# A change to a kernel

A Trainium2 kernel in Tile. Each change is traced through the code before it is run; then its result is given, and at the end why.

## The inputs

From the reference program:

~~~python
D_MODEL = 1024
BATCH = 1
SEQ = 512
DEPTH = 1
D_PLE = 256
HEAD_DIM = 64
ROPE_DIM = HEAD_DIM // 4
ROPE_THETA = 500000.0
N_HEADS_A = 8
N_HEADS_B = 8
WIDTH_A = N_HEADS_A * HEAD_DIM
WIDTH_B = N_HEADS_B * HEAD_DIM
N_IDX_HEADS = 8
IDX_DIM = 64
TOPK_MAX = 256
Q_BLOCK = 128
EPS = 1e-6
NEG = -1e30
SPLITS = (WIDTH_A, HEAD_DIM, HEAD_DIM, WIDTH_A,
          N_IDX_HEADS * IDX_DIM, IDX_DIM, N_IDX_HEADS,
          WIDTH_B, WIDTH_B, WIDTH_B, N_HEADS_B, WIDTH_B)
D_IN = sum(SPLITS)
ROPE_THETA_2 = 10000.0
BLOCK = 128
SWA_HEADS = 8
SWA_KV_HEADS = 2
SWA_GROUP = SWA_HEADS // SWA_KV_HEADS
WINDOW = 128
MLA_HEADS = 8
MLA_NOPE_DIM = 64
MLA_ROPE_DIM = 32
MLA_V_DIM = 64
MLA_QK_DIM = MLA_NOPE_DIM + MLA_ROPE_DIM
Q_LORA_RANK = 384
KV_LORA_RANK = 256
D_FF = -(-8 * D_MODEL // (3 * 256)) * 256
IN_WIDTH = int(sum(IN_SIZES))
IN_OFFSETS = [int(v) for v in np.cumsum(IN_SIZES)[:-1]]
_drawn_inputs = setup_inputs
def setup_inputs(seed=0):
    out = dict(first_inputs(seed))
    for name, value in second_inputs(seed + 1).items():
        if name != "x":
            out[name + "_2"] = value
    return out
def setup_inputs(seed=0):
    import zlib
    import numpy as np
    out = dict(_drawn_inputs(seed))
    spreads = {}
    factors = {'g_post': 4.427,
     'g_ple': 4.707,
     'mix_norm_g_2': 8.0,
     'swa_sinks_2': 182.463,
     'q_norm_g_2': 8.0,
     'kv_norm_g_2': 8.0,
     'ffn_norm_g_2': 5.708,
     'final_norm_g_2': 23.931}
    for name, (base, spread) in spreads.items():
        noise = np.random.default_rng([zlib.crc32(name.encode()), seed]).standard_normal(out[name].shape)
        drawn = base * np.exp(spread * noise) if base else spread * noise
        out[name] = __import__('jax').numpy.asarray(drawn.astype(out[name].dtype))
    for name, factor in factors.items():
        out[name] = (out[name] * factor).astype(out[name].dtype)
    return out
~~~

## The kernel

This version passes the check below. Parts that the changes do not touch are left out, as marked.

~~~python
import itertools
from contextlib import ExitStack, contextmanager
import numpy as np
import concourse.bass as bass
import concourse.tile as tile
from concourse import mybir
from concourse._compat import with_exitstack
from concourse.masks import make_identity
F32 = mybir.dt.float32
FR = mybir.dt.float32r
AF = mybir.ActivationFunctionType
OP = mybir.AluOpType
PSUM = bass.MemoryType.PSUM
S = 512
D = 1024
NB = 4
# ... lines 17 to 22 left out
def two_blocks_kernel(
# ... lines 24 to 27 left out
    w_ukv_2, w_o_swa_2, w_o_mla_2, w_out_2, ffn_norm_g_2, w_gate_2, w_up_2, w_down_2,
    final_norm_g_2, rope_tab, out,
):
    nc = tc.nc
    pool = ctx.enter_context(tc.tile_pool(name="sb", bufs=1))
    psum = ctx.enter_context(tc.tile_pool(name="ps", bufs=1, space=PSUM))
    def unit(name, tag, shape=None, dt=FR):
        return pool.tile(shape or [128, 8, 512], dt, name=name, tag=tag)
    def q4(name, shape=None, dt=F32):
        return pool.tile(shape or [128, 1024], dt, name=name, tag="q4", bufs=2)
    def p2(name, shape=None, dt=F32):
        return pool.tile(shape or [128, 512], dt, name=name, tag="p2", bufs=6)
    def att_tile():
        return pool.tile([128, 512], F32, name="att", tag="att", bufs=1)
    def small(name, n=1, bufs=6):
        return pool.tile([128, n], F32, name=name, tag=f"s{n}_{bufs}", bufs=bufs)
    def mm_bank():
        return psum.tile([128, 512], F32, name="mm", tag="mm", bufs=3)
    def t_bank(name="T"):
        return psum.tile([128, 4, 128], F32, name=name, tag="T", bufs=2)
    def s_bank(name="S"):
        return psum.tile([128, 512], F32, name=name, tag="S", bufs=2)
    def av_bank(name="AV"):
        return psum.tile([128, 512], F32, name=name, tag="AV", bufs=1)
    def blk(i):
        return slice(i * 128, (i + 1) * 128)
# ... lines 54 to 60 left out
    PGO, Q2O = "all", "wait"
    AHEAD = 2
    LATE = {"mla": 3, "pg1": 16, "q2": 8, "o21": 10}
# ... lines 64 to 67 left out
    ident = pool.tile([128, 128], F32, name="ident", tag="ident")
    make_identity(nc, ident)
# ... lines 70 to 75 left out
    ropes = {0: pool.tile([128, NB, 16], F32, name="rope0", tag="rope")}
    xs = unit("xs", "U3", [128, NB, 1024], F32)
    xv = x.rearrange("(b p) d -> p b d", p=128)
    def g_bcast(g, n=1024):
        t = q4("gb")
        nc.sync.dma_start(t[:, :n], bass.AP(tensor=g.tensor, offset=g.offset, ap=[[0, 128], [1, n]]))
        return t
    specs = {
# ... lines 84 to 103 left out
        "e1": ([(w_ple, 512, 512, 0)], 2),
        "pg0": ([(w_ple_gate, 0, 512, 0)], 8),
        "pg1": ([(w_ple_gate, 512, 512, 0)], 8),
        "q2": ([(w_in_2, 0, 512, 0)], 8),
        "kv2": ([(w_in_2, 512, 256, 0)], 8),
        "ql": ([(w_in_2, 768, 384, 0)], 8),
        "kvl": ([(w_in_2, 1152, 288, 0)], 8),
        "ga0": ([(w_in_2, 1440, 512, 0)], 8),
        "ga1": ([(w_in_2, 1952, 512, 0)], 8),
        "gb0": ([(w_in_2, 2464, 512, 0)], 8),
        "gb1": ([(w_in_2, 2976, 512, 0)], 8),
        "uq0": ([(w_uq_2, 0, 192, 0)], 3),
        "ukv0": ([(w_ukv_2, 0, 256, 0)], 2),
        "os0": ([(w_o_swa_2, 0, 256, 0)], 4),
        "uq1": ([(w_uq_2, 192, 192, 0)], 3),
        "ukv1": ([(w_ukv_2, 256, 256, 0)], 2),
        "os1": ([(w_o_swa_2, 256, 256, 0)], 4),
        "uq2": ([(w_uq_2, 384, 192, 0)], 3),
        "ukv2": ([(w_ukv_2, 512, 256, 0)], 2),
        "os2": ([(w_o_swa_2, 512, 256, 0)], 4),
        "uq3": ([(w_uq_2, 576, 192, 0)], 3),
        "ukv3": ([(w_ukv_2, 768, 256, 0)], 2),
        "os3": ([(w_o_swa_2, 768, 256, 0)], 4),
        "om0": ([(w_o_mla_2, 0, 512, 0)], 4),
        "om1": ([(w_o_mla_2, 512, 512, 0)], 4),
# ... lines 129 to 152 stand in the diff
                nc.sync.dma_start(
                    raw[:, :, at:at + n],
                    w[k0 * 128:(k0 + nk) * 128, c0:c0 + n].rearrange("(k p) c -> p k c", p=128))
            raws.append(raw)
    def convert_to(i):
        while len(ws) <= min(i, len(stream) - 1):
# ... lines 159 to 164 stand in the diff
            for js in [slice(j, min(nk, j + cut)) for j in range(0, nk, cut)]:
                nc.scalar.copy(hi[:, js], raw[:, js])
                mark[0] = nc.vector.tensor_sub(lo[:, js], raw[:, js], hi[:, js].bitcast(F32)).ins
            ws.append((hi, lo))
    def used(i):
        spent.add(i)
# ... lines 171 to 177 stand in the diff
        with tc.issue_after(mark[0]):
            side.pop(0)()
    late, done, ordered_ = [], set(), [False]
    def tick(n=1):
        for e in late:
            e[0] -= n
        due = [e for e in late if e[0] <= 0]
        late[:] = [e for e in late if e[0] > 0]
        for e in due:
            e[1]()
    def product(name, act, evac, tok, order="mid", parts=4, ready=None):
        pieces, nkc = specs[name]
        ncols = sum(q[2] for q in pieces)
        f0 = first_of[name]
        step = 1024 // ncols
        ng = -(-nkc // step)
        if order == "mid":
            blocks = [[g] for g in range(ng)]
        elif order == "head":
            blocks = [list(range(min(2, ng)))] + [[g] for g in range(2, ng)]
        elif order == "tail":
            blocks = [[g] for g in range(ng - min(2, ng))] + [list(range(ng - min(2, ng), ng))]
        else:
            blocks = [list(range(ng))]
        seq = []
        for b in blocks:
            kcs = [kc for g in b for kc in range(g * step, min(nkc, g * step + step))]
            seq += [(t, 0, S, kc) for t in range(parts) for kc in kcs]
        if ready:
            seq = [(t, 0, S, kc) for kc in range(nkc) for t in range(parts)]
        if order == "wait":
            cut = min(nkc, 2 * step)
            seq = ([(t, 0, S, kc) for t in range(FIRST) for kc in range(cut)]
                   + [(t, 0, S, kc) for t in range(FIRST) for kc in range(cut, nkc)]
                   + [(t, 0, S, kc) for t in range(FIRST, parts) for kc in range(nkc)])
        if order == "half":
            cut = min(nkc, 2 * step)
            seq = ([(t, 0, S // 2, kc) for t in range(parts) for kc in range(cut)]
                   + [(t, 0, S // 2, kc) for t in range(parts) for kc in range(cut, nkc)]
                   + [(t, S // 2, S // 2, kc) for t in range(parts) for kc in range(nkc)])
        end_of = {kc // step: i for i, (_, _, _, kc) in enumerate(seq)}
        ps = {}
        for i, (t, n0, nn, kc) in enumerate(seq):
            while ready and not ready(kc):
                yield 0
            if t not in ps:
                spare = t == 3 and (ready or order != "all" or ordered_[0] and not fine[0])
                ps[t] = s_bank("mm") if spare else mm_bank()
            g, j = divmod(kc, step)
            convert_to(f0 + g)
            wh, wl = ws[f0 + g]
            ah, al = act(kc)
            if tok:
                o = ps[t][:, :ncols]
                ops = [(ah[:, blk(t)], wh[:, j]), (ah[:, blk(t)], wl[:, j]), (al[:, blk(t)], wh[:, j])]
            else:
                c = slice(t * 128, (t + 1) * 128)
# ... lines 235 to 237 left out
            last = kc == nkc - 1 and n0 + nn == S
            for k, (x_, m) in enumerate(ops):
                nc.tensor.matmul(o, x_, m, start=kc == 0 and k == 0 and n0 == 0, stop=last and k == 2)
            if end_of[g] == i:
                used(f0 + g)
            if last:
                rest = evac(t, ps[t][:, :ncols] if tok else ps[t])
                if rest and ordered_[0]:
                    late.append([LATE[name] if name in LATE else LATE["mla"], rest])
                elif rest:
                    rest()
            yield ncols / 512 if tok else nn / 512
            tick(ncols / 512 if tok else nn / 512)
        late.append([max([e[0] for e in late], default=0), lambda: done.add(name)])
        tick(0)
    def run(gen, every=0):
        for i, _ in enumerate(gen):
            if every and side and i % every == every - 1:
                side_task()
        tick(1e9)
    @contextmanager
    def ordered():
        ordered_[0] = True
        with tc.manual_schedule(engines={mybir.EngineType.PE}):
            yield
            tick(1e9)
        ordered_[0] = False
    def weave(a, b, share=1.0):
        owed, price = {a: 0.0, b: 0.0}, {a: 1.0, b: share}
        while owed:
            for g in sorted(owed, key=owed.get):
# ... lines 269 to 272 left out
                if c:
                    owed[g] += c * price[g]
                    yield c
                    break
            else:
                yield 0
    def taker(*gens):
        g = itertools.chain(*gens)
        owed = [0.0]
        def take(n):
            owed[0] += n
            while owed[0] > 0:
                c = next(g, None)
                if not c:
                    tick(1e9)
# ... lines 288 to 292 left out
    def interleave(steps, take, every=0):
        fine[0] = True
        end = max(t + p[1] + p[2] for t, (_, p) in enumerate(steps))
        with ordered():
            for t in range(end + 1):
                per, _, _, fr = steps[min(t, len(steps) - 1)][1]
# ... lines 299 to 304 left out
                for u, (st, p) in enumerate(steps):
                    if u + p[1] + p[2] == t:
                        st.values()
                for u, (st, p) in enumerate(steps):
# ... lines 309 to 317 left out
    def pair_act(hh, hl):
        return lambda kc: (hh[:, kc, :], hl[:, kc, :])
    def split(hi, lo, src, scale=None):
        if scale is None:
            nc.scalar.copy(hi, src)
            nc.vector.tensor_sub(lo, src, hi.bitcast(F32))
        else:
            nc.scalar.activation(hi, src, AF.Copy, scale=scale)
            nc.vector.scalar_tensor_tensor(lo, src, scale, hi.bitcast(F32), op0=OP.mult, op1=OP.subtract)
    def rstd(ss, n, f=1.0):
        v = small("var")
        nc.gpsimd.tensor_scalar(v, ss, f / n, EPS, op0=OP.mult, op1=OP.add)
        r = small("rstd")
        nc.gpsimd.tensor_tensor(r, v, mhalf, op=OP.pow)
        return r
    def rstd2(ss, n, f=1.0):
        v = small("var")
        nc.gpsimd.tensor_scalar(v, ss[:, 0:1], 1.0 / n, EPS / (f * f), op0=OP.mult, op1=OP.add)
        nc.gpsimd.tensor_scalar(v, ss[:, 1:2], 1.0 / n, v, op0=OP.mult, op1=OP.add)
        r = small("rstd")
        nc.gpsimd.tensor_tensor(r, v, mhalf, op=OP.pow)
        return r
    def sum_sq(src, ss, n=512):
        j = p2("junk")
        nc.scalar.activation(j[:, :n], src, AF.Square, accum_out=ss)
    def to_T(src, n, hh, hl, tb):
        for c in range(0, n, 4):
            m = min(4, n - c)
            T = t_bank()
            for i in range(m):
                nc.tensor.transpose(T[:, i, :], src[:, blk(c + i)], ident)
            split(hh[:, c:c + m, blk(tb)], hl[:, c:c + m, blk(tb)], T[:, :m, :])
    def norm_T(xt, gb, hh, hl, tb):
        xn = q4("xn")
        ss = small("ss")
        nc.scalar.activation(xn, xt, AF.Square, accum_out=ss)
        r = rstd(ss, D)
        nc.vector.scalar_tensor_tensor(xn, xt, r, gb, op0=OP.mult, op1=OP.mult)
        return lambda: to_T(xn, 8, hh, hl, tb)
    def rope_into(dst, src, c0, half, tb, heads, tmp=None):
        rope = ropes[0 if c0 == 0 else 1]
        c = c0 if c0 == 0 else c0 - 16
        cos = rope[:, tb, c:c + half][:, None, :].to_broadcast([128, heads, half])
        sin = rope[:, tb, c + half:c + 2 * half][:, None, :].to_broadcast([128, heads, half])
        n = heads * half
        t = p2("ropet", [128, 512]) if tmp is None else tmp
        a = [t[:, i * n:(i + 1) * n].rearrange("p (h d) -> p h d", d=half) for i in range(2)]
        nc.vector.tensor_mul(a[0], src[:, :, half:2 * half], sin)
        nc.vector.tensor_mul(a[1], src[:, :, 0:half], sin)
        nc.vector.tensor_mul(dst[:, :, 0:half], src[:, :, 0:half], cos)
        nc.vector.tensor_mul(dst[:, :, half:2 * half], src[:, :, half:2 * half], cos)
        nc.vector.tensor_sub(dst[:, :, 0:half], dst[:, :, 0:half], a[0])
        nc.vector.tensor_add(dst[:, :, half:2 * half], dst[:, :, half:2 * half], a[1])
    def q_stack(qs, T, tb, scale=None):
        for o in range(2):
            a, b = (slice(0, 64), slice(64, 128)) if o == 0 else (slice(64, 128), slice(0, 64))
            q_half(qs[a, o::2, blk(tb)], qs[b, o::2, blk(tb)], T[a], scale)
    def q_half(hi, lo, src, scale):
        if scale is None:
            nc.scalar.copy(hi, src)
        else:
            nc.scalar.activation(hi, src, AF.Copy, scale=scale)
        nc.vector.scalar_tensor_tensor(lo, src, 1.0 if scale is None else scale, hi.bitcast(F32),
                                       op0=OP.mult, op1=OP.subtract)
    def softmax_step(Sb, n, mask, sink=None, cq=None):
        P = p2("P")
        nm = small("nm")
        mark[0] = nc.vector.tensor_tensor_reduce(P[:, :n], Sb[:, :n], mask, op0=OP.add, op1=OP.min, scale=1.0,
                                                 scalar=3e38 if sink is None else sink[0], accum_out=nm).ins
        bias = nm
        if cq is not None:
            bias = small("bias")
            nc.gpsimd.tensor_scalar(bias, nm, cq, cq, op0=OP.subtract, op1=OP.add)
        rs = small("rs")
        nc.scalar.activation(P[:, :n], P[:, :n], AF.Exp, bias=bias, scale=-1.0, accum_out=rs)
        if sink is not None:
            es = small("es")
# ... lines 395 to 403 left out
    class Step:
        def __init__(self, scores, turn, values):
            self.scores, self.turn, self.values = scores, turn, values
    class Head:
        def __init__(self, h, qk, v, pair, mask_of, soft, keys, groups, pt_tiles, value_plan, needs=frozenset()):
            self.needs = needs
            self.h, self.qk, self.v, self.pair = h, qk, v, pair
            self.P, self.pt, self.av = {}, {}, None
            self.steps = []
            for qb in range(NB):
                self.steps.append(Step(
                    lambda take, qb=qb: self.do_scores(take, qb, keys(qb), mask_of, soft),
                    lambda qb=qb: self.do_turn(qb, keys(qb), groups, pt_tiles),
                    lambda qb=qb: self.do_values(qb, groups, value_plan)))
# ... lines 418 to 424 left out
        def do_turn(self, qb, keys, groups, pt_tiles):
# ... lines 426 to 428 left out
            ph, pl, place = self.pt[g]
            P = self.P.pop(qb)
            T = t_bank()
# ... lines 432 to 435 left out
        def do_values(self, qb, groups, value_plan):
# ... lines 437 to 441 left out
            ph, pl, _ = self.pt.pop(g)
# ... lines 443 to 450 left out
    class Pair:
        def __init__(self, then):
            self.then, self.att = then, None
# ... lines 454 to 476 left out
    def window_tiles(g):
        ph, pl = q4("ph", [128, 4, 256], FR), q4("pl", [128, 4, 256], FR)
        def place(qb, T):
            k0 = max(0, qb - 1)
            return [(lambda t, kb=kb: t[:, kb, blk(qb - kb)], T[:, kb - k0, :]) for kb in range(k0, qb + 1)]
# ... lines 482 to 489 left out
    def silu_gate(dst, ps):
        th = p2("th")
        nc.scalar.activation(th, ps, AF.Tanh, scale=0.5)
        nc.vector.scalar_tensor_tensor(dst, th, 1.0, ps, op0=OP.add, op1=OP.mult)
    hh, hl = unit("hh", "U0"), unit("hl", "U1")
    ss0 = pool.tile([128, 2], F32, name="ss0", tag="ss0")
    halves = [slice(0, 512), slice(512, 1024)]
    fine[0] = True
    for tb in range(NB):
# ... lines 499 to 507 left out
    for i, c in enumerate(halves):
        xn = p2("xn")
        nc.vector.scalar_tensor_tensor(xn, xs[:, 0, c], r, gb[:, c], op0=OP.mult, op1=OP.mult)
        to_T(xn, 4, hh[:, 4 * i:4 * i + 4], hl[:, 4 * i:4 * i + 4], 0)
    for tb in range(1, NB):
# ... lines 513 to 519 left out
    nc.sync.dma_start(bfb, bass.AP(tensor=b_forget.tensor, offset=b_forget.offset, ap=[[0, 128], [1, 8]]))
    def ev_misc(tb, ps):
# ... lines 522 to 528 left out
        T = t_bank()
# ... lines 530 to 538 left out
    def ev_rope_q(qs, scale):
        def f(tb, ps):
# ... lines 541 to 545 left out
            T = t_bank()
# ... lines 547 to 559 left out
    ft = p2("lf")
# ... lines 561 to 579 left out
    for tb in range(1, NB):
# ... lines 581 to 589 left out
    T = t_bank()
    for tb in range(NB):
# ... lines 592 to 621 left out
    def ev_gate(au):
        def f(c, ps):
            th = p2("th")
# ... lines 625 to 699 left out
    for pi in range(4):
        pair = Pair(lambda att, pi=pi: half_gated(att, aa, pi))
        for h in (2 * pi, 2 * pi + 1):
            steps += causal_head(
                h, lambda Sb, qb, k0, n, h=h: qk_shared(qa, kik[1], h, Sb, qb, k0, n), lambda kb: va[:, kb, :], pair,
# ... lines 705 to 721 left out
    xr = unit("xr", "U5", [128, NB, 1024], F32)
    for tb in range(NB):
        nc.sync.dma_start(xr[:, tb, :], xv[:, tb, :])
    ssq = pool.tile([128, NB, 2], F32, name="ssq", tag="ssq")
    x2h, x2l = unit("x2h", "U0"), unit("x2l", "U1")
    pst = unit("pst", "U4", [128, NB, 256], F32)
    nc.sync.dma_start(pst, p.rearrange("(b p) d -> p b d", p=128))
    pT = [pool.tile([128, 2, 512], FR, name="pT", tag=f"V{i}") for i in range(2)]
    for tb in range(NB):
        to_T(pst[:, tb, :], 2, pT[0], pT[1], tb)
    gb = g_bcast(g_post)
    def ev_out(nh):
        def f(tb, ps):
            nc.vector.tensor_mul(ob[:, tb, 512 * nh:512 * nh + 512], ps, gb[:, 512 * nh:512 * nh + 512])
            sum_sq(ps, ssq[:, tb, nh:nh + 1])
            if nh == 1:
                nc.vector.scalar_tensor_tensor(xr[:, tb, :], ob[:, tb, :], rstd2(ssq[:, tb, :], D), xr[:, tb, :],
                                               op0=OP.mult, op1=OP.add)
                to_T(xr[:, tb, :], 8, x2h, x2l, tb)
        return f
    run(product("out0", pair_act(mh, ml), ev_out(0), True))
    run(product("out1", pair_act(mh, ml), ev_out(1), True, "tail"))
    eb = unit("eb", "U4", [128, NB, 1024], F32)
    def ev_e(nh):
        def f(tb, ps):
            nc.scalar.copy(eb[:, tb, 512 * nh:512 * nh + 512], ps)
        return f
    for nh in range(2):
        run(product(f"e{nh}", lambda kc: (pT[0][:, kc, :], pT[1][:, kc, :]), ev_e(nh), True))
    gs = unit("gs", "U2", [128, 4, 1024], F32)
    for i, g in enumerate((g_ple, mix_norm_g_2)):
        nc.sync.dma_start(gs[:, i, :], bass.AP(tensor=g.tensor, offset=g.offset, ap=[[0, 128], [1, 1024]]))
    gple, gmix = gs[:, 0, :], gs[:, 1, :]
    h2h, h2l = unit("h2h", "U3"), unit("h2l", "U6")
    ssg = pool.tile([128, NB, 2], F32, name="ssg", tag="ssg")
    x3d = tc.dram_tile([S, D], F32, name="x3d")
    x3v = x3d.rearrange("(b p) d -> p b d", p=128)
    def ev_pg(nh):
        def f(tb, ps):
            th = p2("th")
            nc.scalar.activation(th, ps, AF.Tanh, scale=0.5)
            e = eb[:, tb, 512 * nh:512 * nh + 512]
            nc.vector.scalar_tensor_tensor(e, th, 1.0, e, op0=OP.add, op1=OP.mult)
            sum_sq(e, ssg[:, tb, nh:nh + 1])
            eg = [eb[:, tb, 0:512], p2("eg") if nh else eb[:, tb, 0:512]]
            nc.gpsimd.tensor_mul(eg[nh], e, gple[:, 512 * nh:512 * nh + 512])
            if nh == 1:
                r = rstd2(ssg[:, tb, :], D, 0.5)
                for i in range(2):
                    xx = xr[:, tb, 512 * i:512 * i + 512]
                    nc.vector.scalar_tensor_tensor(xx, eg[i], r, xx, op0=OP.mult, op1=OP.add)
                nc.sync.dma_start(x3v[:, tb, :], xr[:, tb, :])
                return norm_T(xr[:, tb, :], gmix, h2h, h2l, tb)
        return f
    X2 = pair_act(x2h, x2l)
    run(product("pg0", X2, ev_pg(0), True, "head"))
    H2 = pair_act(h2h, h2l)
    ropes[1] = pool.tile([128, NB, 96], F32, name="rope1", tag="ct")
# ... lines 780 to 788 left out
    q2 = unit("q2", "U0")
    k2 = [pool.tile([128, 2, 512], FR, name="k2", tag=f"V{i}") for i in range(2)]
    v2 = [pool.tile([128, NB, 2, 64], FR, name="v2", tag=f"V{2 + i}") for i in range(2)]
    sk = pool.tile([128, 2, 8], F32, name="sk", tag="sk")
    nc.sync.dma_start(sk[:, 0, :], bass.AP(tensor=swa_sinks_2.tensor, offset=swa_sinks_2.offset,
                                           ap=[[0, 128], [1, 8]]))
    nc.vector.tensor_scalar(sk[:, 1, :], sk[:, 0, :], -1.0, None, op0=OP.mult)
    def ev_q2(tb, ps):
        st = p2("qst")
        rope_into(st.rearrange("p (h d) -> p h d", d=64), ps.rearrange("p (h d) -> p h d", d=64), 16, 32, tb, 8)
        def f():
            T = t_bank()
            for i in range(4):
                nc.tensor.transpose(T[:, i, :], st[:, blk(i)], ident)
            q_stack(q2, T, tb, -0.125)
        return f
    def ev_kv2(tb, ps):
        st = p2("kst", [128, 2, 2, 64])
        rope_into(st[:, :, 0, :], ps[:, 0:128].rearrange("p (h d) -> p h d", d=64), 16, 32, tb, 2)
        nc.vector.tensor_copy(st[:, :, 1, :], st[:, :, 0, :])
        T = t_bank()
        for i in range(2):
            nc.tensor.transpose(T[:, i, :], st[:, i].rearrange("p a d -> p (a d)"), ident)
        for i in range(2):
            split(k2[i][:, 0, blk(tb)], k2[i][:, 1, blk(tb)], T[:, i, :])
            nc.scalar.copy(v2[i][:, tb, 0, :], ps[:, 128 + 64 * i:192 + 64 * i])
            nc.vector.tensor_sub(v2[i][:, tb, 1, :], ps[:, 128 + 64 * i:192 + 64 * i], v2[i][:, tb, 0, :].bitcast(F32))
    with ordered():
        for _ in itertools.chain(product("pg1", X2, ev_pg(1), True, PGO), product("q2", H2, ev_q2, True, Q2O)):
            pass
    run(product("kv2", H2, ev_kv2, True))
    gq, gkv = p2("gq"), p2("gkv")
    for t, g, n in ((gq, q_norm_g_2, 384), (gkv, kv_norm_g_2, 256)):
        nc.sync.dma_start(t[:, :n], bass.AP(tensor=g.tensor, offset=g.offset, ap=[[0, 128], [1, n]]))
    cq = unit("cq", "U4")
    ckl = pool.tile([128, 2, 512], FR, name="ckl", tag="idx")
    def lat_norm(ps, n, g, hh_, hl_, tb):
        st = p2("lat")
        ss = small("ss")
        nc.scalar.activation(st[:, :n], ps, AF.Square, accum_out=ss)
        r = rstd(ss, n)
        nc.vector.scalar_tensor_tensor(st[:, :n], ps, r, g, op0=OP.mult, op1=OP.mult)
# ... lines 831 to 836 left out
    run(product("ql", H2, ev_ql, True))
    run(product("kvl", H2, ev_kvl, True))
    as_ = unit("as", "U1")
    as_done = []
    ta2, tb2 = unit("ta2", "U2", dt=F32), unit("tb2", "U5", dt=F32)
    def swa_qk(h):
        def f(Sb, qb, k0, n):
            kv = h // 4
            ks = slice(k0, k0 + n)
            nc.tensor.matmul(Sb[:, :n], q2[:, h, blk(qb)], k2[kv][:, 0, ks], start=True, stop=False)
            nc.tensor.matmul(Sb[:, :n], q2[:, h, blk(qb)], k2[kv][:, 1, ks], start=False, stop=True)
        return f
    steps = []
    for pi in range(4):
        pair = Pair(lambda att, pi=pi: (split(as_[:, pi, :], as_[:, 4 + pi, :], att), as_done.append(pi)))
# ... lines 852 to 854 left out
    interleave(paced(steps, SWA), taker(*[product(f"ga{g}", H2, ev_tanh(ta2, g), False, "all") for g in range(2)],
                                        *[product(f"gb{g}", H2, ev_tanh(tb2, g), False, "all") for g in range(2)]))
    SC = -(96.0 ** -0.5)
    am, am_done, qm, km, vm = unit("am", "U0"), set(), [], [], {}
    stages = {}
    def stage(pi):
        if pi == 0:
            return p2("stage", [128, 256])
        tag = "V3" if pi < 3 else "V0"
        if tag not in stages:
            t = pool.tile([128, 4, 256], F32, name="stage", tag=tag)
            stages[tag] = itertools.cycle([t[:, i, :] for i in range(4)])
        return next(stages[tag])
    def heads_T(st, dst, pi, tb, scale):
        def f():
            T = t_bank()
            for i in range(2):
                nc.tensor.transpose(T[:96, i, :], st[:, 96 * i:96 * i + 96], ident)
            d = dst[0][:96, pi % 2]
            split(d[:, 0:2, blk(tb)], d[:, 2:4, blk(tb)], T[:96, :2], scale)
        return f
    def mla_qkv(pi):
        if not qm:
            qm.append(pool.tile([128, 2, 4, 512], FR, name="qm", tag="U3"))
            km.append(pool.tile([128, 2, 4, 512], FR, name="km", tag="U6"))
        vm[pi] = pool.tile([128, NB, 2, 2, 64], FR, name="vm", tag=f"V{(0, 2, 1, 3)[pi]}")
        def ev_uq(tb, ps):
# ... lines 882 to 884 left out
            nc.scalar.copy(s3[:, :, :64], p3[:, :, :64])
            rope_into(s3[:, :, 64:], p3[:, :, 64:], 80, 16, tb, 2, st[:, 192:256])
            return heads_T(st, qm, pi, tb, SC)
        def ev_ukv(tb, ps):
# ... lines 889 to 891 left out
            nc.scalar.copy(s3[:, :, :64], p3[:, :, :64])
# ... lines 893 to 895 left out
        yield from product(f"uq{pi}", lambda kc: (cq[:, kc, :], cq[:, 3 + kc, :]), ev_uq, True, "all")
        yield from product(f"ukv{pi}", lambda kc: (cq[:, 6 + kc, :], ckl[:, kc, :]), ev_ukv, True, "all")
    def am_split(pi):
        return lambda att: (split(am[:, pi, :], am[:, 4 + pi, :], att), am_done.add(pi))
    def mla_qk(pi, i):
        def f(Sb, qb, k0, n):
            q, k, o = qm[0][:96, pi % 2], km[0][:96, pi % 2], Sb[:, :n]
            nc.tensor.matmul(o, q[:, i, blk(qb)], k[:, i, :n], start=True, stop=False)
            nc.tensor.matmul(o, q[:, i, blk(qb)], k[:, 2 + i, :n], start=False, stop=False)
            nc.tensor.matmul(o, q[:, 2 + i, blk(qb)], k[:, i, :n], start=False, stop=True)
        return f
    def ev_ys(g):
        def f(c, ps):
            d = ta2[:, 2 * g + c, :]
            nc.vector.scalar_tensor_tensor(d, d, 1.0, ps, op0=OP.add, op1=OP.mult)
        return f
    def swa_out(g):
        while len(as_done) < 4:
            yield 0
        yield from product(f"os{g}", lambda kc: (as_[:, kc, :], as_[:, 4 + kc, :]), ev_ys(g), False, "all", 2)
    run(weave(mla_qkv(0), swa_out(0)))
    steps = []
    for pi in range(4):
        pair = Pair(am_split(pi))
        for i in range(2):
            steps += paced(causal_head(
                i, mla_qk(pi, i), lambda kb, pi=pi, i=i: vm[pi][:, kb, i].rearrange("p a d -> p (a d)"), pair,
                needs={f"uq{pi}", f"ukv{pi}"}), MLA)
    yh = []
    def ev_ym(g):
        def f(c, ps):
            if not yh:
                yh.extend((unit("yh", "U4"), unit("yl", "U6")))
            i = 4 * g + c
            t = p2("ym")
            nc.vector.scalar_tensor_tensor(t, tb2[:, i, :], 1.0, ps, op0=OP.add, op1=OP.mult)
            nc.vector.tensor_add(t, t, ta2[:, i, :])
            split(yh[0][:, i, :], yh[1][:, i, :], t, 0.5)
        return f
    def mla_out(g, ready=None):
        return product(f"om{g}", lambda kc: (am[:, kc, :], am[:, 4 + kc, :]), ev_ym(g), False, ready=ready)
    interleave(steps, taker(*[weave(mla_qkv(g), swa_out(g), SHARE) for g in range(1, 4)],
# ... lines 938 to 1014 stand in the diff
_INS = ['x', 'p', 'w_in', 'b_forget', 'w_branch_a', 'w_branch_b', 'w_merge', 'w_out', 'g_pre', 'g_post',
        'w_ple', 'w_ple_gate', 'g_ple', 'mix_norm_g_2', 'w_in_2', 'swa_sinks_2', 'q_norm_g_2', 'w_uq_2',
        'kv_norm_g_2', 'w_ukv_2', 'w_o_swa_2', 'w_o_mla_2', 'w_out_2', 'ffn_norm_g_2', 'w_gate_2', 'w_up_2',
        'w_down_2', 'final_norm_g_2']
_SHAPES = {
    'x': (S, D), 'p': (S, 256), 'w_in': (D, 3792), 'b_forget': (8,), 'w_branch_a': (512, D),
    'w_branch_b': (512, D), 'w_merge': (D, 2 * D), 'w_out': (D, D), 'g_pre': (D,), 'g_post': (D,),
    'w_ple': (256, D), 'w_ple_gate': (D, D), 'g_ple': (D,), 'mix_norm_g_2': (D,), 'w_in_2': (D, 3488),
    'swa_sinks_2': (8,), 'q_norm_g_2': (384,), 'w_uq_2': (384, 768), 'kv_norm_g_2': (256,),
    'w_ukv_2': (256, D), 'w_o_swa_2': (512, D), 'w_o_mla_2': (512, D), 'w_out_2': (D, D),
    'ffn_norm_g_2': (D,), 'w_gate_2': (D, DFF), 'w_up_2': (D, DFF), 'w_down_2': (DFF, D),
    'final_norm_g_2': (D,),
}
def _rope_tables():
    pos = np.arange(S, dtype=np.float32)[:, None]
    half = 8
    fa = np.float32(500000.0) ** (-np.arange(half, dtype=np.float32) / np.float32(half))
    f64 = np.float32(10000.0) ** (-np.arange(0, 64, 2, dtype=np.float32) / np.float32(64))
    f32_ = np.float32(10000.0) ** (-np.arange(0, 32, 2, dtype=np.float32) / np.float32(32))
    cols = []
    for fr in (fa, f64, f32_):
        ang = pos * fr[None, :]
        cols += [np.cos(ang), np.sin(ang)]
    return np.ascontiguousarray(np.concatenate(cols, axis=1).astype(np.float32))
def kernel(**inputs):
# ... lines 1040 to 1043 left out
    for name in _INS:
        a = np.ascontiguousarray(np.asarray(inputs[name]).reshape(_SHAPES[name]))
        arrays[f"in_{name}_dram"] = a
        args.append(nc.dram_tensor(f"in_{name}_dram", a.shape, mybir.dt.from_np(a.dtype), kind="ExternalInput").ap())
    tab = _rope_tables()
    arrays["rope_tab_dram"] = tab
    args.append(nc.dram_tensor("rope_tab_dram", tab.shape, F32, kind="ExternalInput").ap())
    args.append(nc.dram_tensor("out_0_dram", (S, D), F32, kind="ExternalOutput").ap())
# ... lines 1052 to 1054 left out
    return np.asarray(r.results[0]["out_0_dram"]).reshape(1, S, D)
~~~

## The check

Each version is built for the chip and then run in the instruction-level simulator with its race detector on. The run must end, and the outputs must be finite and agree with the reference within bounds. A version can fail by a data race, a semaphore race, a deadlock, NaN or inf, wrong values, a read of memory that it has not written, or a refusal by the build. The simulator fills memory that was never written with NaN and refuses most reads of bytes that still belong to an earlier tile. Tile gives a tile its slot at its first write; tiles of one tag take their slots in the order in which the code first writes them, while other ready work may be reordered; a deadlock over slots is found when the kernel is built.

## Change 1, to the kernel above

~~~diff
--- before.py
+++ after.py
@@ -129,24 +129,73 @@
         "o20": ([(w_out_2, 0, 512, 0)], 8),
         "o21": ([(w_out_2, 512, 512, 0)], 8),
     }
+    SEVEN = {"A11": ("B11", 1, True), "S1": ("T1", 3, True), "S2": ("T2", 2, True), "A12": ("B21", 1, False),
+             "S3": ("T3", 2, False), "A22": ("T4", 4, True), "S4": ("B22", 3, False)}
+    ring, sums = {}, []
+    class Quarters:
+        n_loads, n_sums = 0, 0
+        def __init__(self, w, c0, n):
+            self.w, self.c0, self.half, self.parts = w, c0, n // 2, {}
+        def view(self, t):
+            return t[:, :4 * self.half].rearrange("p (k c) -> p k c", c=self.half)
+        def load(self, name):
+            i, Quarters.n_loads = Quarters.n_loads % 6, Quarters.n_loads + 1
+            if i not in ring:
+                if i < 4:
+                    if 0 not in ring:
+                        t = unit("quart", "U3", [128, 4, 1024], F32)
+                        ring.update({j: t[:, j, :] for j in range(4)})
+                else:
+                    ring[i] = pool.tile([128, 1024], F32, name="quart", tag="raw", bufs=2)
+            t = self.parts[name] = self.view(ring[i])
+            c, k = self.c0 + self.half * (name[1] == "2"), 512 * (name[2] == "2")
+            nc.sync.dma_start(t, self.w[k:k + 512, c:c + self.half].rearrange("(k p) c -> p k c", p=128))
+        def add(self, name):
+            i, Quarters.n_sums = Quarters.n_sums % 3, Quarters.n_sums + 1
+            if len(sums) <= i:
+                sums.append(pool.tile([128, 1024], F32, name="qsum", tag="idx") if i == 0 else q4("qsum"))
+            t = self.parts[name] = self.view(sums[i])
+            a, op, b = {"S1": ("A21", OP.add, "A22"), "S2": ("S1", OP.subtract, "A11"),
+                        "S3": ("A11", OP.subtract, "A21"), "S4": ("A12", OP.subtract, "S2")}[name]
+            nc.gpsimd.tensor_tensor(t, self.parts[a], self.parts[b], op=op)
+        def load_for(self, name):
+            for q in {"S1": ("A21", "A22"), "A11": ("A11",), "A12": ("A12",)}.get(name, ()):
+                self.load(q)
+            return self
+        def part(self, name):
+            if name[0] == "S":
+                self.add(name)
+            return self.parts[name]
+    specs_tail = {f"dn{i}": ([(w_down_2, 512 * i, 512, 0)], 22) for i in range(2)}
+    quartered = []
     for i in range(6):
-        n = 512 if i < 5 else 256
-        specs[f"fg{i}"] = ([(w_gate_2, 512 * i, n, 0)], 8)
-        specs[f"fu{i}"] = ([(w_up_2, 512 * i, n, 0)], 8)
-    for i in range(2):
-        specs[f"dn{i}"] = ([(w_down_2, 512 * i, 512, 0)], 22)
+        for w in (w_gate_2, w_up_2):
+            quartered.append(Quarters(w, 512 * i, 512 if i < 5 else 256))
+    early = ("A11", "A12")
+    seven = [(g, name) for g in (0, 1) for name in early]
+    seven += [(g, name) for g in (0, 1) for name in SEVEN if name not in early]
+    seven += [(g, name) for g in range(2, 12) for name in SEVEN]
     stream, first_of = [], {}
-    for name, (pieces, nkc) in specs.items():
-        first_of[name] = len(stream)
-        ncols = sum(q[2] for q in pieces)
-        step = 1024 // ncols
-        stream += [(pieces, k, min(step, nkc - k), ncols) for k in range(0, nkc, step)]
+    def enter(some):
+        for name, (pieces, nkc) in some.items():
+            first_of[name] = len(stream)
+            ncols = sum(q[2] for q in pieces)
+            step = 1024 // ncols
+            stream.extend((pieces, k, min(step, nkc - k), ncols) for k in range(0, nkc, step))
+    enter(specs)
+    first_of["seven"] = len(stream)
+    stream += [(quartered[g], name, 4, quartered[g].half) for g, name in seven]
+    enter(specs_tail)
+    specs.update(specs_tail)
     raws, ws = [], []
     fine = [False]
     spent, upto = set(), [0]
     def load_to(i):
         while len(raws) <= min(i, len(stream) - 1):
             pieces, k0, nk, ncols = stream[len(raws)]
+            if isinstance(pieces, Quarters):
+                raws.append(pieces.load_for(k0))
+                continue
             raw = pool.tile([128, 1024], F32, name="raw", tag="raw", bufs=2)
             raw = raw[:, :nk * ncols].rearrange("p (k c) -> p k c", c=ncols)
             for w, c0, n, at in pieces:
@@ -159,6 +208,8 @@
             load_to(len(ws))
             pieces, k0, nk, ncols = stream[len(ws)]
             raw = raws[len(ws)]
+            if isinstance(raw, Quarters):
+                raw = raw.part(k0)
             hi, lo = [pool.tile([128, 1024], FR, name=t, tag=t, bufs=4)[:, :nk * ncols].rearrange(
                 "p (k c) -> p k c", c=ncols) for t in ("wh", "wl")]
             cut = (nk + 1) // 2 if fine[0] else nk
@@ -171,7 +222,8 @@
         while upto[0] in spent:
             upto[0] += 1
         convert_to(upto[0] + 3)
-        load_to(upto[0] + 5)
+        last = min(upto[0] + 5, len(stream) - 1)
+        load_to(last - isinstance(stream[last][0], Quarters))
     side = []
     mark = [None]
     def side_task():
@@ -938,77 +990,177 @@
                             mla_out(0, lambda kc: left[0] <= AHEAD and kc in am_done)))
     run(mla_out(1))
     yh, yl = yh
-    x4 = unit("x4", "U3", [128, NB, 1024], F32)
+    x4 = unit("x4", "U5", [128, NB, 1024], F32)
+    x4d = tc.dram_tile([S, D], F32, name="x4d")
+    x4v = x4d.rearrange("(b p) d -> p b d", p=128)
     for tb in range(NB):
         nc.sync.dma_start(x4[:, tb, :], x3v[:, tb, :])
-    h3h, h3l = unit("h3h", "U0"), unit("h3l", "U1")
     gffn = g_bcast(ffn_norm_g_2)
+    h3f = unit("h3f", "U2", dt=F32)
+    acts = {}
+    def act_pair(name):
+        if name not in acts:
+            if name == "T4":
+                acts[name] = [pool.tile([128, 4, 256], FR, name="t4", tag=f"V{i}") for i in range(2)]
+            else:
+                names, tag = {"B11": (("B11", "B21"), "U0"), "B21": (("B11", "B21"), "U0"),
+                              "T3": (("T3", "B22"), "U1"), "B22": (("T3", "B22"), "U1"),
+                              "T1": (("T1", "T2"), "U6"), "T2": (("T1", "T2"), "U6")}[name]
+                t = unit("acts", tag, [128, 4, 4, 256])
+                for i, n in enumerate(names):
+                    acts[n] = [t[:, 2 * i], t[:, 2 * i + 1]]
+        return acts[name]
+    def act_split(name, tb, src):
+        hi, lo = act_pair(name)
+        split(hi[:, :, blk(tb % 2)], lo[:, :, blk(tb % 2)], src)
+    def quarters_T(xn, tb):
+        for c in range(0, 8, 4):
+            T = t_bank()
+            for i in range(4):
+                nc.tensor.transpose(T[:, i, :], xn[:, blk(c + i)], ident)
+            nc.scalar.copy(h3f[:, c:c + 4, blk(tb)], T)
+            if tb < 2:
+                act_split(("B11", "B21")[c // 4], tb, h3f[:, c:c + 4, blk(tb)])
+        if tb < 2:
+            return
+        b11, b21 = [h3f[:, c:c + 4, blk(tb - 2)] for c in (0, 4)]
+        b12, b22 = [h3f[:, c:c + 4, blk(tb)] for c in (0, 4)]
+        t1, t2, t3, t4 = [p2("tsum", [128, 4, 128]) for _ in range(4)]
+        nc.gpsimd.tensor_sub(t1, b12, b11)
+        act_split("T1", tb, t1)
+        nc.gpsimd.tensor_sub(t2, b22, t1)
+        act_split("T2", tb, t2)
+        nc.gpsimd.tensor_sub(t3, b22, b12)
+        act_split("T3", tb, t3)
+        nc.gpsimd.tensor_sub(t4, t2, b21)
+        act_split("T4", tb, t4)
+        act_split("B22", tb, b22)
     def ev_o2(nh):
         def f(tb, ps):
             xx = x4[:, tb, 512 * nh:512 * nh + 512]
             nc.vector.tensor_add(xx, xx, ps)
             if nh == 1:
-                return norm_T(x4[:, tb, :], gffn, h3h, h3l, tb)
+                nc.sync.dma_start(x4v[:, tb, :], x4[:, tb, :])
+                xn = q4("xn")
+                ss = small("ss")
+                nc.scalar.activation(xn, x4[:, tb, :], AF.Square, accum_out=ss)
+                r = rstd(ss, D)
+                nc.vector.scalar_tensor_tensor(xn, x4[:, tb, :], r, gffn, op0=OP.mult, op1=OP.mult)
+                return lambda: quarters_T(xn, tb)
         return f
     run(product("o20", pair_act(yh, yl), ev_o2(0), True))
-    H3 = pair_act(h3h, h3l)
-    fa = {}
-    def chunk(i):
-        return fa[i // 4][:, i % 4, :], fa[i // 4][:, 4 + i % 4, :]
-    places = ["U5", "U2", "U4", "U6"]
-    groups = [(0, 4), (4, 4), (8, 4), (12, 4), (16, 4), (20, 2)]
-    for gi, (c0, n) in enumerate(groups):
-        if gi == 5:
-            f5 = [pool.tile([128, 2, 512], FR, name="fa5", tag=f"V{i}") for i in range(2)]
-        ag = [pool.tile([128, 2, 512], F32, name="ag", tag=f"V{2 + i}") for i in range(2)]
-        def ev_g(c, ps, ag=ag):
-            silu_gate(ag[c // 2][:, c % 2, :], ps)
-        if gi < 4:
-            fa[gi] = unit(f"fa{gi}", places[gi])
-        elif gi == 4:
-            f4 = [q4("fa4", [128, 2, 512], FR) for _ in range(2)]
-            f4.append(pool.tile([128, 2, 512], FR, name="fa4", tag="idx"))
-            f4 = [(t[:, 0, :], t[:, 1, :]) for t in f4] + [(p2("fa4", dt=FR), p2("fa4", dt=FR))]
-        def place(i):
-            if i < 16:
-                return chunk(i)
-            if i < 20:
-                return f4[i - 16]
-            return f5[0][:, i - 20, :], f5[1][:, i - 20, :]
-        def ev_u(c, ps, ag=ag, c0=c0):
-            t = ag[c // 2][:, c % 2, :]
-            nc.vector.scalar_tensor_tensor(t, ps, 0.5, t, op0=OP.mult, op1=OP.mult)
-            hi, lo = place(c0 + c)
-            split(hi, lo, t)
-        if gi == 0:
-            with ordered():
-                for _ in itertools.chain(product("o21", pair_act(yh, yl), ev_o2(1), True, "all"),
-                                         product("fg0", H3, ev_g, False, "half", n)):
-                    pass
-        else:
-            run(product(f"fg{gi}", H3, ev_g, False, "mid", n))
-        run(product(f"fu{gi}", H3, ev_u, False, "mid", n))
+    fa_tiles, gates = {}, {}
+    def fa_at(c):
+        i = c // 8
+        if i not in fa_tiles:
+            fa_tiles[i] = unit("fa", ("U5", "U2", "U4")[i], dt=F32)
+        return fa_tiles[i], c % 8
+    class Sevenfold:
+        def __init__(self, g):
+            self.g, self.n, self.R, self.s = g, quartered[g].half // 128, {}, {}
+        def bank(self, i):
+            if i not in self.R:
+                b = s_bank("R") if i == 1 else mm_bank()
+                self.R[i] = b[:, :256 * self.n].rearrange("p (c t) -> p c t", c=self.n)
+            return self.R[i]
+        def sb(self, name):
+            return p2(name)[:, :256 * self.n].rearrange("p (c t) -> p c t", c=self.n)
+        def out(self, half, t, v):
+            c, n = half * self.n, self.n
+            tok = slice(256 * t, 256 * t + 256)
+            if self.g % 2 == 0:
+                if half not in gates:
+                    gates[half] = pool.tile([128, 2, 512], F32, name="ag", tag=f"V{2 + half}")
+                d = gates[half][:, :n, tok]
+                th = self.sb("th")
+                nc.scalar.activation(th, v, AF.Tanh, scale=0.5)
+                nc.vector.scalar_tensor_tensor(d, th, 1.0, v, op0=OP.add, op1=OP.mult)
+            else:
+                ft, at = fa_at(4 * (self.g // 2) + c)
+                nc.vector.tensor_mul(ft[:, at:at + n, tok], v, gates[half][:, :n, tok])
+        def plus(self, name, a, b, op=OP.add):
+            t = self.sb(name)
+            nc.vector.tensor_tensor(t, a, b, op=op)
+            return t
+        def run(self, name, hi, lo):
+            b, i, first = SEVEN[name]
+            bh, bl = act_pair(b)
+            R = self.bank(i)
+            for c in range(self.n):
+                cs = slice(128 * c, 128 * c + 128)
+                for kc in range(4):
+                    for k, (w, m) in enumerate(((hi, bh), (hi, bl), (lo, bh))):
+                        nc.tensor.matmul(R[:, c, :], w[:, kc, cs], m[:, kc, :], start=first and c + kc + k == 0,
+                                         stop=kc == 3 and k == 2, skip_group_check=True)
+                    yield 0.5
+            s, R = self.s, self.R
+            if name == "A11":
+                s["p1"] = self.sb("p1")
+                nc.scalar.copy(s["p1"], R[1])
+            elif name == "S2":
+                s["u2"] = self.plus("u2", s["p1"], R[2])
+            elif name == "A12":
+                self.out(0, 0, R[1])
+            elif name == "S3":
+                s["u3"] = self.plus("u3", s["p1"], R[2])
+                self.out(1, 1, self.plus("c22", s["u3"], R[3]))
+            elif name == "A22":
+                self.out(1, 0, self.plus("c21", s["u3"], R[4], OP.subtract))
+            elif name == "S4":
+                self.out(0, 1, self.plus("c12", s["u2"], R[3]))
+    def sevenfold():
+        groups = {}
+        for i, (g, name) in enumerate(seven, first_of["seven"]):
+            if g not in groups:
+                groups[g] = Sevenfold(g)
+            if name == "S1" and g % 2 == 0:
+                gates.clear() if g else None
+            convert_to(i)
+            for c in groups[g].run(name, *ws[i]):
+                yield c
+                tick(c)
+            used(i)
+    with ordered():
+        for _ in itertools.chain(product("o21", pair_act(yh, yl), ev_o2(1), True, "all"), sevenfold()):
+            pass
     ssf = pool.tile([128, NB, 2], F32, name="ssf", tag="ssf")
     ov = out.rearrange("(b p) d -> p b d", p=128)
-    gfin = unit("gfin", "U0", [128, 4, 1024], F32)[:, 0, :]
-    nc.sync.dma_start(gfin, bass.AP(tensor=final_norm_g_2.tensor, offset=final_norm_g_2.offset,
-                                    ap=[[0, 128], [1, 1024]]))
-    fin = unit("fin", "U1", [128, NB, 1024], F32)
+    gfin = g_bcast(final_norm_g_2)
+    x5 = unit("x5", "U3", [128, NB, 1024], F32)
+    for tb in range(NB):
+        nc.sync.dma_start(x5[:, tb, :], x4v[:, tb, :])
+    fparts = []
+    def place(i):
+        while len(fparts) <= min(21, i + 3):
+            j = len(fparts)
+            if j < 20:
+                if j % 4 == 0:
+                    t = unit("fs", ("U0", "U6", "U1", "U5", "U2")[j // 4])
+                    fparts_at[0] = t
+                hi, lo = fparts_at[0][:, j % 4, :], fparts_at[0][:, 4 + j % 4, :]
+            else:
+                t = pool.tile([128, 2, 512], FR, name="fs", tag=f"V{j - 20}")
+                hi, lo = t[:, 0, :], t[:, 1, :]
+            ft, at = fa_at(j)
+            split(hi, lo, ft[:, at, :], 0.5)
+            fparts.append((hi, lo))
+        return fparts[i]
+    fparts_at = [None]
     def ev_dn(nh):
         def f(tb, ps):
             c = halves[nh]
-            xx, o = x4[:, tb, c], fin[:, tb, c]
+            xx = x5[:, tb, c]
             nc.vector.tensor_add(xx, xx, ps)
             sum_sq(xx, ssf[:, tb, nh:nh + 1])
             if nh == 0:
-                nc.gpsimd.tensor_mul(o, xx, gfin[:, c])
+                nc.gpsimd.tensor_mul(xx, xx, gfin[:, c])
                 return
             r = rstd2(ssf[:, tb, :], D)
-            oa = fin[:, tb, halves[0]]
-            nc.scalar.activation(oa, oa, AF.Copy, scale=r)
-            nc.vector.scalar_tensor_tensor(o, xx, r, gfin[:, c], op0=OP.mult, op1=OP.mult)
+            xa = x5[:, tb, halves[0]]
+            nc.scalar.activation(xa, xa, AF.Copy, scale=r)
+            nc.vector.scalar_tensor_tensor(xx, xx, r, gfin[:, c], op0=OP.mult, op1=OP.mult)
             for q in halves if tb == NB - 1 else [slice(0, 1024)]:
-                nc.sync.dma_start(ov[:, tb, q], fin[:, tb, q])
+                nc.sync.dma_start(ov[:, tb, q], x5[:, tb, q])
         return f
     for nh in range(2):
         run(product(f"dn{nh}", place, ev_dn(nh), True, "mid" if nh == 0 else "tail"))
~~~

### Trace

1. The diff, in order.
 - `SEVEN`, `Quarters`: weight quarters go into a six-slot ring (four quarters of a `U3` tile, two `raw` tiles). Sums go into three tiles (`idx`, two `q4`).
 - `stream`: seven entries per group, 12 groups, then `dn0`, `dn1`.
 - `load_to`, `convert_to`, `used`: branches for `Quarters`.
 - `x4` moves to `U5` and is spilled to `x4d`; `h3f` takes `U2`. Activation sums take `U0`, `U1`, `U6`, `V0`, `V1`, with `tsum` in `p2`.
 - `Sevenfold`: banks from tags `S` and `mm`, gates in `V2`/`V3`, products in `fa` (`U5`, `U2`, `U4`).
 - Tail: `x5` in `U3`, `fs` splits, in-place final norm.

2. Algebra. `load` makes A_ij with i the column half and j the k half. The sums are S1=A21+A22, S2=S1-A11, S3=A11-A21, S4=A12-S2, and T1=B12-B11, T2=B22-T1, T3=B22-B12, T4=T2-B21. Bank 1 holds A11·B11, then gains A12·B21, giving C11. Bank 2 holds S2T2, then gains S3T3. Bank 3 holds S1T1, then gains S4B22. Bank 4 holds A22T4. `u2`=P1+S2T2; `u3` is read after S3, so it holds U3. `c22`=u3+R3 is read while R3 is still S1T1 alone, because S4 comes last. `c21`=u3-R4 and `c12`=u2+R3. These are the Winograd identities, and `out(half, t)` indices match.

3. Do the written bits hold with one start per bank? `start=first and c + kc + k == 0` fires for c=0 only. The c=1 half (columns 256–511) has no start. The Trainium skill's PSUM page says a first matmul clears the bits of the whole 2 KiB bank over the quadrants written, so c=1 overwrites first, then adds. A12, S3 and S4 have `first` False and add on set bits. `p1` and `u2` read between the two products; the hardware allows such a synchronised mid-group read, and Tile orders the accesses. With n=1 (groups 10 and 11) 256 columns are used. Closed.

4. Ring reuse. Seven-indices: A11_0=0, A12_0=1, A11_1=2, A12_1=3, S1_0..S4_0=4..8, S1_1=9. Loads: A11_0→0, A12_0→1, A11_1→2, A12_1→3, A21_0→4, A22_0→5, A21_1→0, A22_1→1. Does A21_1 overwrite A11_0 before S3_0 reads it? `load_to(last - isinstance(...))` loads up to upto+4; index 9 is loaded at upto=5, after `convert_to(8)`, where S2_0, S3_0 and S4_0 were already emitted. A11_2 (index 14, slot 2) follows `convert_to(13)`. In the steady case A22_{g+1} replaces A11_g after the whole of g is converted, and A12_{g+1} replaces A21_g. The last group (base 44) has A11 in 2, A21 in 3, A22 in 4, A12 in 5. Values are right in emission order; Tile orders the write-after-reads.

5. The `raw` tag at the end. With N the first `dn0` entry, load N is emitted at upto=N-5 after `convert_to(N-2)`: slot 4 (A22_11) is finished, while slot 5 (A12_11) still awaits S4 at N-1. Load N+1 comes at upto=N-4, after `convert_to(N-1)`. Each new tile therefore finds one slot with no later reader. No cycle.

6. Sums. Slots go modulo 3: S1_0=0, S2_0=1, S3_0=2, S4_0=0; S4 reads slot 1. For group 1: S1=1, S2=2, S3=0, S4=1, reading 2. S4 overwrites S1's slot, whose S2 read and conversion were emitted earlier. Operands are SBUF on GpSimd, which is legal.

7. Slots of `q4`. `gffn` holds one, so the xn tiles pass through the other. `LATE["o21"]` is 10 and each o21 matmul step ticks 1. Transposes of tb 0 and 1 fall at ticks 17 and 25, inside o21. tb 2 has 1 left at the end of o21 and fires after two 0.5 yields; tb 3 fires after 18 yields, in A11 of group 1. S1_0 is the fifth product, so T1..T4 and B22 are written before their readers. B11 and B21 (tb 0, 1) are complete before A11_0. Can qsum 1 and 2 block xn_3? They are first written after it in code order; they wait for `gffn` and xn_3, whose releases need only PE work before S2_0. Closed.

8. Slots of `p2` (six). Emission: tsum×4 (tb 2), p1_0, th, tsum×4 (tb 3), p1_1 and later. p1_0 with four tsums and a passing th is six, and the th and tsums free without further products. In group 0 after S3: p1_1, u2, u3, c22, th make five. Holds that need a later p2 tile, such as p1_0's, which lasts until `u3` is written, fit in the six slots.

9. Unit slots. `x4` in `U5` follows `tb2`, last read in om1. `fa` 0 takes `U5` at A12 of group 1; the last x4 accesses were emitted in o21's evacuations, and they need only PE work already placed ahead (xn_3 needs the tb 2 transposes). `h3f` (`U2`) ends at tb 3, long before `fa` 1 at group 5. `U6` (`yl`) is rewritten at tb 2, after o21's matmuls. `U3` was `qm`; the first quarter load comes in o21, after MLA. Closed.

10. Gates. `gates.clear()` runs at S1 of even g>0, before any output of that group, since A11 outputs nothing. Group 1's early A12 reads gate half 0, tokens 0–255, written by group 0's A12. Last writes: c=20, 21 → `fa` 2 positions 4, 5.

11. Banks. Tag `S` holds R1 of groups 0 and 1 at once, two slots. `mm` takes banks 3, 2, 4 of a group; the next group's wait only for earlier evacuations. VectorE instructions have one PSUM input each. No PE cycle.

12. Tail. Twice silu times up, split with 0.5. `place` writes fs in `U5` at j=12, after reads of c 0–7, and in `U2` at j=16, after c 15. `V0`/`V1` end with T4. `x5` reads `x4d` through a tracked DRAM tile, and `U3`'s ring is finished. In dn0 the in-place `tensor_mul` follows `sum_sq`'s read; in dn1 the first half is scaled by r, the second by r and gfin. Correct.

13. Forecast. The riskiest access is A21_1's load over A11_0, closed by `convert_to(upto[0] + 3)` running before `load_to(last - ...)`. What remains is rounding growth from the sums, which the three-term hi/lo products keep small, and the simulator's view of regrouped matmuls, for which `skip_group_check=True` is given. No fault was found; a pass is expected.

Verdict before the run: it passes the check (chance of passing: 83 in 100).

### Result

The version passed the check. It also gave the right result on a Trainium2 chip.

## Why change 1 passed

A near version deadlocked:

~~~text
DeadlockException: Deadlock detected!
Tile raw_11826 (needed by I-11827, InstDMACopy from kernel.py::201) is waiting for a slot of tag 'raw' (without tag= or offset=, a tile's tag is its name) of pool 'sb' (bufs=2); all of that tag's slots are held by quart_9254, quart_9256.
Tile x5_11938 (needed by I-11939, InstDMACopy from kernel.py::1127) is waiting for a slot of tag 'U3' of pool 'sb' (bufs=1); all of that tag's slots are held by quart_9046.
Tile xn_9275 (needed by I-9277, InstActivation from kernel.py::1042) is waiting for a slot of tag 'q4' of pool 'sb' (bufs=2); all of that tag's slots are held by gb_8951, qsum_9259.
[cut]
~~~

From that version to this one:

~~~diff
--- before.py
+++ after.py
@@ -152,15 +152,16 @@
             nc.sync.dma_start(t, self.w[k:k + 512, c:c + self.half].rearrange("(k p) c -> p k c", p=128))
         def add(self, name):
-            if not sums:
-                sums.append(pool.tile([128, 1024], F32, name="qsum", tag="idx"))
-                sums.extend(q4("qsum") for _ in range(2))
             i, Quarters.n_sums = Quarters.n_sums % 3, Quarters.n_sums + 1
+            if len(sums) <= i:
+                sums.append(pool.tile([128, 1024], F32, name="qsum", tag="idx") if i == 0 else q4("qsum"))
             t = self.parts[name] = self.view(sums[i])
             a, op, b = {"S1": ("A21", OP.add, "A22"), "S2": ("S1", OP.subtract, "A11"),
                         "S3": ("A11", OP.subtract, "A21"), "S4": ("A12", OP.subtract, "S2")}[name]
             nc.gpsimd.tensor_tensor(t, self.parts[a], self.parts[b], op=op)
-        def part(self, name):
+        def load_for(self, name):
             for q in {"S1": ("A21", "A22"), "A11": ("A11",), "A12": ("A12",)}.get(name, ()):
                 self.load(q)
+            return self
+        def part(self, name):
             if name[0] == "S":
                 self.add(name)
@@ -194,5 +195,5 @@
             pieces, k0, nk, ncols = stream[len(raws)]
             if isinstance(pieces, Quarters):
-                raws.append(pieces.part(k0))
+                raws.append(pieces.load_for(k0))
                 continue
             raw = pool.tile([128, 1024], F32, name="raw", tag="raw", bufs=2)
@@ -208,4 +209,6 @@
             pieces, k0, nk, ncols = stream[len(ws)]
             raw = raws[len(ws)]
+            if isinstance(raw, Quarters):
+                raw = raw.part(k0)
             hi, lo = [pool.tile([128, 1024], FR, name=t, tag=t, bufs=4)[:, :nk * ncols].rearrange(
                 "p (k c) -> p k c", c=ncols) for t in ("wh", "wl")]
@@ -220,5 +223,6 @@
             upto[0] += 1
         convert_to(upto[0] + 3)
-        load_to(upto[0] + 5)
+        last = min(upto[0] + 5, len(stream) - 1)
+        load_to(last - isinstance(stream[last][0], Quarters))
     side = []
     mark = [None]
~~~

The tightest place is tag `q4` with two slots. `gffn` holds one until the last `xn` is computed, so the fourth `xn` must be written before any `qsum` takes the other, because a `qsum` tile lives through all twelve groups.

In `product`, `used(f0 + g)` runs before `evac`. At o21's last matmul it makes `upto[0]` the index of the first sevenfold entry, F.

In the near version `load_to` ran `raws.append(pieces.part(k0))`, which included `add`. With `load_to(upto[0] + 5)`, S2 of group 0 (F+5) wrote its `q4` tile before `ev_o2` wrote the fourth `xn`. The message shows that state: `xn_9275` waits, and the slots are held by `gb_8951` and `qsum_9259`. The waits for `raw` and `U3` are likely downstream.

Here `load_to` only calls `load_for`, and `raw = raw.part(k0)` sits in `convert_to`, bounded by `upto[0] + 3`. S2 of group 0 is therefore written only when `upto[0]` is F+2, after two sevenfold products.

Moving the sums later opens a ring risk: A22 of group 1 reuses the slot of A12 of group 0, which S4 (F+8) still reads. `load_to(last - isinstance(stream[last][0], Quarters))` delays that load to `upto[0]` = F+5, after `convert_to(F+8)`.

The deciding rule is the one stated under "The check": a slot is given at first write, and tiles of one tag are first written in code order.

The trace in hindsight. The forecast was right. Step 7 decided it: qsum 1 and 2 "are first written after it in code order", which the near version violated for qsum 1, the tile that S2 of group 0 writes. It did not derive that `used` precedes `evac`, but the claim recounts correctly.

Step 9 has one false phrase, "the first quarter load comes in o21". At o20's last `used`, `upto[0]` is F-4, so `load_to` reaches F and A11 of group 0 is loaded during o20. This is still after MLA, so the `U3` conclusion stands.

Step 4's ring numbers recount correctly. Step 13 names A21 over A11, though the pair the subtraction protects is A22 over A12. The pass settles the doubts on slots and `skip_group_check=True` for this build. The chip run also gave the right result.

To carry over. When a change adds long-lived tiles to a small shared tag, find the exact call that first writes each one, prefetch calls included, and check that, unless a slot is left over, it follows every tile of that tag that must be written before the long-lived ones can be released. When work moves from load to use, recheck that no ring slot is reloaded before its delayed reader.
